# A change to a kernel

A Trainium2 kernel in Tile. Each change is traced through the code before it is run; then its result is given, and at the end why.

## The inputs

From the reference program:

~~~python
D_MODEL = 1024
BATCH = 1
SEQ = 512
DEPTH = 2
DEC_BATCH = 1
DEC_SEQ = 256
PAST_LEN = 128
GRID_W = 64
HEAD_DIM = 64
NA_HEADS = 8
NA_WIDTH = NA_HEADS * HEAD_DIM
NA_WIN_H_MAX = 8
NA_WIN_W = 16
GQA_Q_HEADS = 8
GQA_KV_HEADS = 2
GQA_Q_WIDTH = GQA_Q_HEADS * HEAD_DIM
GQA_KV_WIDTH = GQA_KV_HEADS * HEAD_DIM
ROPE_AXIS_DIM = HEAD_DIM // 2
ROPE_THETA = 10000.0
Q_BLOCK = 128
EPS = 1e-6
IN_SPLITS = (NA_WIDTH, NA_WIDTH, NA_WIDTH, NA_WIDTH,
             GQA_Q_WIDTH, GQA_KV_WIDTH, GQA_KV_WIDTH, GQA_Q_WIDTH,
             D_MODEL, D_MODEL)
D_IN = sum(IN_SPLITS)
kernel_name = "hybrid_natten_gqa_axial_encoder"
_drawn_inputs = setup_inputs
def setup_inputs(seed: int = 0) -> dict:
    key = jax.random.key(seed)
    ks = jax.random.split(key, 16)
    f32 = jnp.float32
    d = D_MODEL
    nrm = lambda k, shape: jax.random.normal(k, shape, dtype=f32)
    return {
        "x_prompt": nrm(ks[0], (BATCH, SEQ, d)),
        "x_sample": nrm(ks[1], (DEC_BATCH, DEC_SEQ, d)),
        "c_prompt": nrm(ks[2], (BATCH, d)),
        "c_sample": nrm(ks[3], (DEC_BATCH, d)),
        "norm_g": 1.0 + 0.02 * nrm(ks[4], (DEPTH, d)),
        "w_ada": nrm(ks[5], (DEPTH, d, 3 * d)) * (0.5 * d ** -0.5),
        "b_ada": 0.01 * nrm(ks[6], (DEPTH, 3 * d)),
        "w_in": nrm(ks[7], (DEPTH, d, D_IN)) * d ** -0.5,
        "b_gate": 0.01 * nrm(ks[8], (DEPTH, 2 * d)),
        "rpb": 0.02 * nrm(ks[9], (DEPTH, NA_HEADS, 2 * NA_WIN_H_MAX - 1, 2 * NA_WIN_W - 1)),
        "q_norm_g": 1.0 + 0.02 * nrm(ks[10], (DEPTH, HEAD_DIM)),
        "k_norm_g": 1.0 + 0.02 * nrm(ks[11], (DEPTH, HEAD_DIM)),
        "w_pa": nrm(ks[12], (DEPTH, NA_WIDTH, d)) * NA_WIDTH ** -0.5,
        "w_pb": nrm(ks[13], (DEPTH, GQA_Q_WIDTH, d)) * GQA_Q_WIDTH ** -0.5,
        "w_out": nrm(ks[14], (DEPTH, d, d)) * d ** -0.5,
        "final_g": 1.0 + 0.02 * nrm(ks[15], (d,)),
    }
def setup_inputs(seed=0):
    import zlib
    import numpy as np
    out = dict(_drawn_inputs(seed))
    spreads = {}
    factors = {'norm_g': 8.0,
     'b_ada': 8.0,
     'b_gate': 8.0,
     'rpb': 8.0,
     'q_norm_g': 8.0,
     'k_norm_g': 8.0,
     'final_g': 2.847}
    for name, (base, spread) in spreads.items():
        noise = np.random.default_rng([zlib.crc32(name.encode()), seed]).standard_normal(out[name].shape)
        drawn = base * np.exp(spread * noise) if base else spread * noise
        out[name] = __import__('jax').numpy.asarray(drawn.astype(out[name].dtype))
    for name, factor in factors.items():
        out[name] = (out[name] * factor).astype(out[name].dtype)
    return out
~~~

## The kernel

This version passes the check below. Parts that the changes do not touch are left out, as marked.

~~~python
from contextlib import ExitStack
import concourse.bass as bass
import concourse.tile as tile
from concourse import mybir
from concourse._compat import with_exitstack
F32 = mybir.dt.float32
F32R = mybir.dt.float32r
BF16 = mybir.dt.bfloat16
I32 = mybir.dt.int32
AF = mybir.ActivationFunctionType
ALU = mybir.AluOpType
AX = mybir.AxisListType
D = 1024
KC = 8
NP = 512
NS = 256
NT = NP + NS
DEPTH = 2
EPS = 1e-6
NGEN = 24
RPB_LEN = 1184
SC = dict(
# ... lines 23 to 29 stand in the diff
    RQ=31,
    QF=4,
    QT=10,
    QTT=2,
    QS=5,
    QST=13,
    KF=5,
    KT=14,
    SGQ=16,
    RG=83,
    SR0=90,
    SR1=40,
    AHS=3,
    TL=3,
    DP=5,
    DPE=4,
)
SIDE = ((0, 2), (1, 1), (1, 0), (1, 2))
@with_exitstack
def trunk(ctx: ExitStack, tc: tile.TileContext, xT, xq, wst, wad, wsd, vec, gain, trig, mask, eye, rpb, yT):
    nc = tc.nc
    A, V, G, T, S = nc.scalar, nc.vector, nc.gpsimd, nc.tensor, nc.sync
    const = ctx.enter_context(tc.tile_pool(name="const", bufs=1))
    hidp = ctx.enter_context(tc.tile_pool(name="hidp", bufs=1))
    wp = ctx.enter_context(tc.tile_pool(name="wp", bufs=2))
    vp = ctx.enter_context(tc.tile_pool(name="vp", bufs=2))
    genp = ctx.enter_context(tc.tile_pool(name="genp", bufs=1))
    ppool = ctx.enter_context(tc.tile_pool(name="ppool", bufs=4))
    ptp = ctx.enter_context(tc.tile_pool(name="ptp", bufs=2))
    up = ctx.enter_context(tc.tile_pool(name="up", bufs=1))
    bmp = ctx.enter_context(tc.tile_pool(name="bmp", bufs=2))
    smp = ctx.enter_context(tc.tile_pool(name="smp", bufs=6))
    drp = ctx.enter_context(tc.tile_pool(name="drp", bufs=1, space=bass.MemoryType.DRAM))
    ps_acc = ctx.enter_context(tc.tile_pool(name="ps_acc", bufs=3, space=bass.MemoryType.PSUM))
    ps_s = ctx.enter_context(tc.tile_pool(name="ps_s", bufs=2, space=bass.MemoryType.PSUM))
    ps_t = ctx.enter_context(tc.tile_pool(name="ps_t", bufs=2, space=bass.MemoryType.PSUM))
    ps_o = ctx.enter_context(tc.tile_pool(name="ps_o", bufs=1, space=bass.MemoryType.PSUM))
    ident = const.tile([128, 128], F32, name="ident")
    ones = const.tile([128, 128], F32, name="ones")
    masks = const.tile([128, 4, 256], BF16, name="masks")
    vecs = const.tile([128, 120], F32, name="vecs")
    cst = const.tile([128, 128], F32R, name="cst")
    c32 = const.tile([128, 8, 32], F32, name="c32")
    csil = const.tile([128, 3, 16], F32, name="csil")
    ada_t = {}
    for l in range(DEPTH):
        for k in ("a", "shift", "gate"):
            ada_t[l, k] = const.tile([128, 8, 2], F32, name=f"ada_{k}{l}")
    bgh = const.tile([128, 32], F32, name="bgh")
    bhalf = const.tile([128, 16], F32, name="bhalf")
    sel = const.tile([128, 4], F32, name="sel")
    eps = const.tile([128, 1], F32, name="eps")
    scrap = const.tile([128, 1], F32, name="scrap")
    onehot = const.tile([128, 19], F32R, name="onehot")
    def v_c():
        return vecs[:, 0:16]
    def v_ng(l):
        return vecs[:, 16 + 8 * l:24 + 8 * l]
    def v_bada(l, s):
        o = 32 + 24 * l + 8 * s
        return vecs[:, o:o + 8]
    v_fg = vecs[:, 112:120]
    def pitch(ap):
        return ap.ap[0]
    def mm(out, lhsT, rhs, start, stop):
        T.matmul(out=out, lhsT=lhsT, rhs=rhs, start=start, stop=stop, skip_group_check=True)
    free = [f"g{i}" for i in range(NGEN)]
    owner = {}
    def galloc(shape, dtype, name):
        tag = free.pop(0)
        t = genp.tile(shape, dtype, tag=tag, name=name)
        owner[id(t)] = (tag, t)
        return t
    def gfree(t):
        tag, _ = owner.pop(id(t))
        free.append(tag)
    step_no = [0]
    later = {}
    slots = []
    credit = [0.0]
# ... lines 110 to 117 left out
        for fn in later.pop(step_no[0], []):
            fn()
    def slot_one():
        for fn in slots.pop(0):
# ... lines 122 to 144 left out
        for fn in side.pop(0):
# ... lines 146 to 171 left out
    def split_one(now=True):
        low_all()
        if done_split[0] >= len(splits):
            return
        name, k = splits[done_split[0]]
        i = done_split[0]
        w_load(i + 1)
        hi = wp.tile([128, 1024], F32R, tag="whi", name="whi", bufs=4)
        lo = wp.tile([128, 1024], F32R, tag="wlo", name="wlo", bufs=4)
        wts.setdefault(name, []).append((hi, lo))
        r = raws.pop(i)
        A.activation(out=hi, in_=r, func=AF.Copy)
        done_split[0] += 1
        def low():
            key = f"{name[0]}{name[2] if len(name) > 2 else ''}{k}"
            eng = G if key in SC["PW"] and (name[1] or name[0] != "va") else V
            eng.tensor_sub(out=lo, in0=r, in1=hi.bitcast(F32))
            if i > 1:
                w_load(i + 3)
        lows.append(low)
        if now:
            low_all()
    lows = []
    def low_all():
        while lows:
            lows.pop(0)()
    def need_split(name):
        a, n = chunk_of[name]
        while done_split[0] < a + n:
            split_one()
        low_all()
    def need_unit(name, k):
        while done_split[0] <= chunk_of[name][0] + k:
            split_one()
        low_all()
# ... lines 207 to 209 left out
    def ahead(name):
        a, n = chunk_of[name]
        nxt = a + n
        if done_split[0] <= nxt + 1 and done_split[0] >= nxt and nxt < len(splits):
            nm = splits[nxt][0]
            nn = chunk_of[nm][1]
            if done_split[0] < nxt + nn:
                split_one(False)
                defer(2, low_all)
    hid = {}
    RNG = ((0, NP), (NP, NS))
    def hid_t(l, g, k, x, rb, st, own=False):
        n = RNG[g][1]
        t1 = x if own else galloc([128, n], F32, "t1")
        V.scalar_tensor_tensor(out=t1, in0=x, scalar=ada_t[l, "a"][:, k, g:g + 1],
                               in1=rb, op0=ALU.mult, op1=ALU.mult)
        st[k] = t1
    def hid_hi(l, g, k, st):
# ... lines 228 to 230 left out
        A.activation(out=hi, in_=st[k], func=AF.Identity, bias=ada_t[l, "shift"][:, k, g:g + 1])
        hid[g, k] = (hi, lo)
    def hid_lo(l, g, k, st):
        t1 = st.pop(k)
        hi, lo = hid[g, k]
        V.scalar_tensor_tensor(out=lo, in0=t1, scalar=ada_t[l, "shift"][:, k, g:g + 1],
                               in1=hi.bitcast(F32), op0=ALU.add, op1=ALU.subtract)
        if id(t1) in owner:
            gfree(t1)
    def hid_chain(l, g, xs):
        cell = {}
        st = {}
        out = rms_chain(g, cell)
# ... lines 244 to 255 left out
    def out_chain(g, xs):
        cell = {}
        o, n = RNG[g]
        out = rms_chain(g, cell)
        def piece(k):
            y = galloc([128, n], F32, "y")
            V.scalar_tensor_tensor(out=y, in0=xs[g][k], scalar=v_fg[:, k:k + 1],
                                   in1=cell["rb"], op0=ALU.mult, op1=ALU.mult)
# ... lines 264 to 274 left out
    def sumsq_add(k, x, g, late=False, eng=V):
        o, n = RNG[g]
        if k == 0:
            a = galloc([128, n], F32, "ssq")
            ssq[g] = a
            A.activation(out=a, in_=x, func=AF.Square)
        else:
            q = galloc([128, n], F32, "sq")
            A.activation(out=q, in_=x, func=AF.Square)
            def add():
                eng.tensor_add(out=ssq[g], in0=ssq[g], in1=q)
                gfree(q)
            if late:
                defer(1, add)
            else:
                add()
    def newton_parts(x, n):
        y = smp.tile([128, n], F32, tag=f"ny{n}", name="ny", bufs=1)
        a = smp.tile([128, n], F32, tag=f"na{n}", name="na", bufs=1)
        def first():
            V.tensor_scalar(out=y.bitcast(I32), in0=x.bitcast(I32), scalar1=1, scalar2=None,
                            op0=ALU.logical_shift_right)
            V.tensor_scalar(out=y.bitcast(I32), in0=y.bitcast(I32), scalar1=-1, scalar2=0x5F3759DF,
                            op0=ALU.mult, op1=ALU.add)
        def refine():
            V.scalar_tensor_tensor(out=a, in0=y, scalar=-0.5, in1=y, op0=ALU.mult, op1=ALU.mult)
            V.tensor_mul(out=a, in0=a, in1=x)
            V.scalar_tensor_tensor(out=y, in0=a, scalar=1.5, in1=y, op0=ALU.add, op1=ALU.mult)
# ... lines 303 to 305 left out
        for fn in parts:
            fn()
        return y
    def rms_chain(g, cell):
        o, n = RNG[g]
        nt = n // 128
        def a_():
            acc = ssq.pop(g)
            ps = ps_t.tile([128, nt], F32, tag="t", name="ssps")
            for i in range(nt):
                mm(ps[:, i:i + 1], acc[:, 128 * i:128 * i + 128], ones[:, 0:1], i == 0, i == nt - 1)
            gfree(acc)
            cell["ps"] = ps
        def b_():
            ms = smp.tile([128, nt], F32, tag="ms", name="ms")
            V.tensor_scalar(out=ms, in0=cell["ps"], scalar1=1.0 / D, scalar2=EPS, op0=ALU.mult, op1=ALU.add)
            cell["r"] = newton(ms, nt)
        def c_():
            rb = ps_s.tile([128, n], F32, tag="s", name="rb")
            r = cell["r"]
            for i in range(nt):
                mm(rb[:, 128 * i:128 * i + 128], r[:, i:i + 1].to_broadcast([128, 128]), ident, i == 0, i == nt - 1)
            cell["rb"] = rb
        return [[a_], [b_], [], [c_]]
    def ada_fin(l, sec, i, pt, n=2):
# ... lines 331 to 336 left out
        elif sec == 1:
            src = smp.tile([128, n, 2], F32, tag=f"adasum{n}", name="adasum")
            V.tensor_add(out=src, in0=pt, in1=b)
            gg = v_ng(l)[:, sl].unsqueeze(2).to_broadcast([128, n, 2])
            V.scalar_tensor_tensor(out=dst, in0=src, scalar=1.0, in1=gg, op0=ALU.add, op1=ALU.mult)
        else:
            bh = bhalf[:, 8 * l + n * i:8 * l + n * i + n].unsqueeze(2).to_broadcast([128, n, 2])
            V.scalar_tensor_tensor(out=dst, in0=pt, scalar=0.5, in1=bh, op0=ALU.mult, op1=ALU.add)
    def ada_rows(acc):
        rows = smp.tile([128, 256], F32, tag="otmp", name="rows", bufs=1)
        A.activation(out=rows, in_=acc, func=AF.Copy)
# ... lines 348 to 353 left out
    def ada_side(groups, ahead_):
# ... lines 355 to 363 left out
        def add(n, u):
            h, kc = divmod(u, KC)
            r = raw.pop((n, u))
            for g in range(2):
                c = csil[:, 2, 2 * kc + g:2 * kc + g + 1]
                if kc == 0:
                    acc[n, h, g] = galloc([128, 512], F32, "adaacc")
                    V.tensor_scalar(out=acc[n, h, g], in0=r, scalar1=c, scalar2=None, op0=ALU.mult)
                else:
                    V.scalar_tensor_tensor(out=acc[n, h, g], in0=r, scalar=c, in1=acc[n, h, g],
                                           op0=ALU.mult, op1=ALU.add)
        def parts(n, h):
            for g in range(2):
# ... lines 377 to 379 left out
                A.activation(out=hi, in_=a, func=AF.Copy)
# ... lines 381 to 392 left out
        def to_rows(grp):
            rows = smp.tile([128, NP], F32, tag="otmp", name="arows", bufs=1)
            A.activation(out=rows[0:4 * len(grp), :], in_=cell[grp][0:4 * len(grp), :], func=AF.Copy)
# ... lines 396 to 409 left out
        for grp in groups:
            for n in grp:
                for u in range(16):
# ... lines 413 to 415 left out
                    at(k, lambda n=n, u=u: add(n, u))
# ... lines 417 to 456 left out
    def wide_pass(name, groups, evac, alloc, first=True):
        for n, tiles in enumerate(groups):
            cur = {}
            for q in range(4):
                for j, i in enumerate(tiles):
                    def f(q=q, j=j, i=i, n=n, tiles=tiles, cur=cur):
# ... lines 463 to 469 left out
                        if j == len(tiles) - 1:
                            if n == 0 and first and q < 2 and done_split[0] <= chunk_of[name][0] + q + 2:
                                split_one(False)
                                defer(1, low_all)
# ... lines 474 to 477 left out
    def feat_chunk(name, src, nk, evac, ksteps=2, groups=(0, 1), keep=False, sep=False, late=False):
        cur = {}
        per = ksteps
        def mms(out, m, g, k, st):
# ... lines 482 to 488 left out
            ms = slice(128 * m, 128 * m + 128)
            mm(out, hi[:, ms], xh[:, sl], st, False)
            mm(out, hi[:, ms], xl[:, sl], False, False)
            mm(out, lo[:, ms], xh[:, sl], False, k == nk - 1)
# ... lines 493 to 527 left out
    def evac_v(t, acc):
# ... lines 529 to 531 left out
        for i in range(2):
# ... lines 533 to 537 left out
            A.activation(out=hi_o, in_=src, func=AF.Copy)
# ... lines 539 to 557 left out
    def evac_q(Q, hp, src, sl, fold=False, scale=0.125):
# ... lines 559 to 566 left out
        for s, a, b in pieces:
# ... lines 568 to 571 left out
            A.activation(out=h, in_=s, func=AF.Copy, scale=scale)
            defer(1, lambda h=h, lo=lo, s=s: V.scalar_tensor_tensor(
                out=lo, in0=s, scalar=scale, in1=h.bitcast(F32), op0=ALU.mult, op1=ALU.subtract))
    def evac_k(Kh, Kl, hp, src, sl):
# ... lines 576 to 578 left out
        A.activation(out=h, in_=src[p0:p0 + 64], func=AF.Copy)
        A.activation(out=Kh[p1:p1 + 64, sl], in_=src[p0:p0 + 64], func=AF.Copy)
# ... lines 581 to 584 left out
    def evac_o1(hp, op, n):
        p0 = 64 * hp
        p1 = 64 - p0
        tmp = smp.tile([128, NP], F32, tag="otmp", name="otmp", bufs=1)
        A.activation(out=tmp[p0:p0 + 64, 0:n], in_=op[p1:p1 + 64, 0:n], func=AF.Copy, scale=0.5)
        return tmp
    def evac_o2(dst, hp, op, tmp, o, n):
        p0 = 64 * hp
        V.scalar_tensor_tensor(out=dst[p0:p0 + 64, o:o + n], in0=op[p0:p0 + 64, 0:n], scalar=0.5,
                               in1=tmp[p0:p0 + 64, 0:n], op0=ALU.mult, op1=ALU.add)
    def evac_pt1(t):
        h = ptp.tile([128, 2, 256], F32R, tag="pth", name="pth")
        A.activation(out=h, in_=t, func=AF.Copy)
# ... lines 598 to 600 left out
        V.tensor_sub(out=lo, in0=t, in1=h.bitcast(F32))
        return h, lo
    def bm_build(l, h):
# ... lines 604 to 613 left out
        def add(o, mk, u, r):
            G.tensor_tensor(out=o.rearrange("p (c r) -> p c r", r=r), in0=u,
                            in1=mk.rearrange("p (c r) -> p c r", r=r), op=ALU.add)
        add(bm[:, 0, :], masks[:, 0, :], pv(0, 32), 8)
        add(bm[:, 1, 0:128], masks[:, 1, 0:128], pv(8, 16), 8)
        add(bm[:, 1, 128:256], masks[:, 1, 128:256], pv(8, 16), 8)
        add(bm[:, 2, 0:160], masks[:, 2, 0:160], sv(8, 40), 4)
        G.tensor_copy(out=bm[:, 2, 160:256], in_=masks[:, 2, 160:256])
        add(bm[:, 3, 96:256], masks[:, 3, 96:256], sv(0, 40), 4)
        G.tensor_copy(out=bm[:, 3, 0:96], in_=masks[:, 3, 0:96])
        return bm
    def na_slots(l, h, base, Q, Kh, Kl, v4, dst, on_done, first):
# ... lines 626 to 647 left out
        def bias_max(u):
            sp = st.pop(("s", u))
            P = ppool.tile([128, 2, 256], F32, tag="p", name="p")
            ss = smp.tile([128, 8], F32, tag="ss", name="ss")
            bm = st["bm"]
            for j in range(2):
                bi = (1, 0, 0, 0, 2, 3)[2 * u + j]
                V.tensor_tensor_reduce(out=P[:, j, :], in0=sp[:, j, :], in1=bm[:, bi, :], scale=-1.0,
                                       scalar=3e38, op0=ALU.add, op1=ALU.min, accum_out=ss[:, j:j + 1])
            st["p", u] = (P, ss)
        def exps(u):
            P, ss = st["p", u]
            for j in range(2):
                A.activation(out=P[:, j, :], in_=P[:, j, :], func=AF.Exp, scale=-1.0,
                             bias=ss[:, j:j + 1], accum_out=ss[:, 2 + j:3 + j])
        def norm(u):
            P, ss = st["p", u]
            V.reciprocal(out=ss[:, 4:6], in_=ss[:, 2:4])
            if roping[0]:
                for j in range(2):
                    V.tensor_scalar(out=P[:, j, :], in0=P[:, j, :], scalar1=ss[:, 4 + j:5 + j], scalar2=None,
                                    op0=ALU.mult)
# ... lines 670 to 745 left out
    def gqa_slots(base, h, vg, dst, on_done):
# ... lines 747 to 768 left out
        def rowmax(i):
            sp = st["s", i]
            ss = smp.tile([128, 8], F32, tag="ss", name="gss")
# ... lines 772 to 777 left out
        def exps(i):
            sp, ss = st["s", i]
            P = ppool.tile([128, 512], F32, tag="p", name="gp")
            if i < 4:
                A.activation(out=P, in_=sp, func=AF.Exp, bias=ss[:, 0:1], accum_out=ss[:, 2:3])
            else:
                for j in range(2):
                    A.activation(out=P[:, 256 * j:256 * j + 256], in_=sp[:, 256 * j:256 * j + 256], func=AF.Exp,
                                 bias=ss[:, j:j + 1], accum_out=ss[:, 2 + j:3 + j])
            st["p", i] = P
        def norm(i):
            _, ss = st.pop(("s", i))
            P = st["p", i]
            n = 1 if i < 4 else 2
            w = 512 // n
            V.reciprocal(out=ss[:, 4:4 + n], in_=ss[:, 2:2 + n])
            pv_ = P.rearrange("p (a b) -> p a b", a=n)
            G.tensor_mul(out=pv_, in0=pv_, in1=ss[:, 4:4 + n].unsqueeze(2).to_broadcast([128, n, w]))
        def trans(half, w):
            t = ps_t.tile([128, 2, 256], F32, tag="t", name="gtp")
            for q in range(2):
                for j in range(2):
                    if half < 2:
                        b = 2 * w + q
                        src = st["p", 2 * half + j][:, 128 * b:128 * b + 128]
                    else:
                        src = st["p", 4][:, 256 * j + 128 * q:256 * j + 128 * q + 128]
                    T.transpose(t[:, q, 128 * j:128 * j + 128], src, ident)
            st["t", half, w] = t
        def ev(half, w):
            st["pt", half, w] = evac_pt1(st["t", half, w])
        def el(half, w):
            st["pt", half, w] = evac_pt2(st.pop(("t", half, w)), st["pt", half, w])
        def pv(half):
            o = ps_o.tile([128, NP], F32, tag="o", name="go")
            nb = 4 if half < 2 else 2
            n = 0
            for b in range(nb):
                for pt in st["pt", half, b // 2]:
                    mm(o[:, 0:256], vg[:, (b if half < 2 else 4 + b), vi, :], pt[:, b % 2, :], n == 0, n == 2 * nb - 1)
                    n += 1
            st["o", half] = o
        def o1(half):
            st["tmp"] = evac_o1(hp, st["o", half], 256)
        def o2(half):
            evac_o2(dst[h // 2], hp, st.pop(("o", half)), st.pop("tmp"), 256 * half, 256)
        for i, k in enumerate((0, 2, 4, 6, 8)):
            at(k, lambda i=i: scores(i))
            at(k + 1, lambda i=i: rowmax(i))
            at(k + 2, lambda i=i: exps(i))
            at(k + 3, lambda i=i: norm(i))
        at(9, on_done)
        for k, hw in ((7, (0, 0)), (8, (0, 1)), (12, (1, 0)), (13, (1, 1)), (17, (2, 0))):
            at(k, lambda hw=hw: trans(*hw))
            at(k + 1, lambda hw=hw: ev(*hw))
            at(k + 2, lambda hw=hw: el(*hw))
        for k, half in ((12, 0), (17, 1), (21, 2)):
            at(k, lambda half=half: pv(half))
            at(k + 1, lambda half=half: o1(half))
            at(k + 2, lambda half=half: o2(half))
    bms = {}
    roping = [False]
    GQ = []
    GK = []
    slots_abs = []
    def push_slots(upto=None):
        n = len(slots_abs) if upto is None else min(upto, len(slots_abs))
        while pushed[0] < n:
            slots.append(slots_abs[pushed[0]])
            pushed[0] += 1
    pushed = [0]
    order = []
    for l in range(DEPTH):
        order += [("va", l)]
        order += [("pair", l, p) for p in range(4)]
        order += [("qb", l), ("kvb", l)]
        order += [("za", l, 0), ("za", l, 1)]
        for i in range(4):
            order += [("ga", l, i), ("pa", l, i)]
        order += [("zb", l, 0), ("zb", l, 1)]
        for i in range(4):
            order += [("gb", l, i), ("pb", l, i)]
        order += [("wo", l, i) for i in range(4)] + [("wor", l, i) for i in range(2)]
    for nm in order:
        plan_chunk(nm, 1 if nm[0] in ("pa", "pb") else 4 if nm[0] in WIDE else 2)
    assert pos[0] == n_half, (pos[0], n_half)
    todo = list(order)
    def nxt(name):
        assert todo.pop(0) == name, name
    with tc.manual_schedule():
        S.dma_start(out=vecs, in_=vec)
        A.dma_start(out=ident, in_=eye)
        V.memset(ones, 1.0)
        V.memset(cst.bitcast(F32), 0.0)
        V.memset(c32, 0.0)
        c32s = galloc([128, 8, 32], F32, "c32s")
        G.memset(c32s, 0.0)
# ... lines 875 to 880 stand in the diff
        V.tensor_copy(out=c32[:, :, 0:2], in_=csv)
        V.tensor_copy(out=c32s[:, :, 2:4], in_=csv)
        V.memset(eps, EPS)
        V.memset(onehot.bitcast(F32), 0.0)
        V.tensor_copy(out=onehot[:, 11:12], in_=ones[:, 0:1])
        V.tensor_add(out=sel, in0=ident[:, 0:4], in1=ident[:, 32:36])
        V.tensor_add(out=sel, in0=sel, in1=ident[:, 64:68])
        V.tensor_add(out=sel, in0=sel, in1=ident[:, 96:100])
        for l in range(DEPTH):
            V.tensor_scalar(out=bhalf[:, 8 * l:8 * l + 8], in0=v_bada(l, 2), scalar1=0.5, scalar2=None, op0=ALU.mult)
        V.tensor_scalar(out=bgh, in0=vecs[:, 80:112], scalar1=0.5, scalar2=None, op0=ALU.mult)
        jobs = []
        def job(eng, dur, deps, fn, rank=0.0, at=0.0):
            jobs.append(dict(eng=eng, dur=dur, deps=list(deps), fn=fn, rank=rank, at=at, n=len(jobs)))
            return len(jobs) - 1
        def run_jobs(lag=0.22):
            done, t_free, queue = {}, dict(PE=0.0, ACT=0.0, DVE=0.0, POOL=0.0), list(jobs)
            out = []
            while queue:
                best = None
                for j in queue:
                    if any(d not in done for d in j["deps"]):
                        continue
                    ready = max([j["at"]] + [done[d] + (0.02 if jobs[d]["eng"] == j["eng"] else lag) for d in j["deps"]])
                    start = max(ready, t_free.get(j["eng"], 0.0))
                    key = (start, j["rank"], j["n"])
                    if best is None or key < best[0]:
                        best = key, j
                (start, _, _), j = best
                done[j["n"]] = start + j["dur"]
                if j["eng"] in t_free:
                    t_free[j["eng"]] = start + j["dur"]
                out.append((start, j["n"], j["fn"]))
                queue.remove(j)
            n0, until = SC["WARM"]
            t = 1.2 + 0.43 * min(n0, 9) + 0.227 * max(n0 - 9, 0)
            for j in sorted((j for j in jobs if j["eng"] == "PE"), key=lambda j: done[j["n"]]):
                start = done[j["n"]] - j["dur"]
                while t + 0.5 < min(start, until):
                    out.append((t, -1, lambda: warm(1)))
                    t += 0.3
                t = max(t, done[j["n"]])
            warm(n0)
            for _, _, fn in sorted(out + plan, key=lambda p: p[:2]):
                fn()
        plan = []
        def load_x(k):
            S.dma_start(out=xs[0][k], in_=xT[128 * k:128 * k + 128, 0:NP])
        dma = [0.0]
        def load(units, fn):
            t = SC["T0"] + SC["U"] * dma[0]
            dma[0] += units
            plan.append((t - SC["LA"], -1, fn))
            return t + SC["U"] * units
        quarter = {}
        def q_load(sec, k):
            raw = galloc([128, 2, 256], F32, "adaraw")
            S.dma_start(out=raw, in_=wad[sec, k])
            quarter[sec, k] = raw
        acc_of = {}
        def q_mul(sec, k):
            i, q = divmod(k, 4)
            if q == 1:
                pool, tag = (ps_s, "s") if sec else (ps_t, "t")
                acc_of[sec, i] = pool.tile([128, 256], F32, tag=tag, name="adap")
            acc = acc_of[sec, i]
            raw = [quarter.pop((sec, k - 1)), quarter.pop((sec, k))]
            for g in range(4):
                mm(acc[32 * g:32 * g + 32, :], c32[:, 2 * q - 2 + g, :], raw[g // 2][:, g % 2, :], q == 1, q == 3)
            for t_ in raw:
                gfree(t_)
        rows_of = {}
        def c_rows(sec, i):
            rows_of[sec, i] = ada_rows(acc_of.pop((sec, i)))
        def c_col(sec, i):
            rows_of[sec, i] = ada_col(rows_of[sec, i])
        def c_fin(sec, i):
            ada_fin(0, sec, i, rows_of.pop((sec, i)))
        jfin, jrow = {}, {}
        last_fin = []
        first_q = []
        def q_plan(sec, i):
            deps = [jrow[sec, i - 1]] if i else []
            for k in range(4 * i, 4 * i + 4):
                t = load(1, lambda k=k: q_load(sec, k))
                if k % 2:
                    m = job("PE", 0.6, deps, lambda k=k: q_mul(sec, k), 0, t)
# ... lines 968 to 970 left out
            jrow[sec, i] = job("ACT", 0.4, [m], lambda: c_rows(sec, i), 0)
            c = job("PE", 0.5, [jrow[sec, i]] + last_fin, lambda: c_col(sec, i), 0)
            jfin[sec, i] = job("DVE", 0.4, [c], lambda: c_fin(sec, i), 0)
            last_fin[:] = [jfin[sec, i]]
        def both(i, ks):
            def fn():
                if ks[0] == (1, 4 * i + 1):
                    acc_of[i] = ps_s.tile([128, 256], F32, tag="s", name="adap")
                for sec, kk in ks:
                    q = kk % 4
                    raw = [quarter.pop((sec, kk - 1)), quarter.pop((sec, kk))]
                    for g in range(4):
                        mm(acc_of[i][32 * g:32 * g + 32, :], (c32 if sec else c32s)[:, 2 * q - 2 + g, :],
                           raw[g // 2][:, g % 2, :], sec == 1 and q == 1, sec == 0 and q == 3)
                    for t_ in raw:
                        gfree(t_)
            return fn
        def q_both(i):
            ts = []
            for sec in (1, 0):
                for kk in range(4 * i, 4 * i + 4):
                    ts.append(load(1, lambda sec=sec, kk=kk: q_load(sec, kk)))
            prev = [jrow[s, i - 1] for s in (1, 0)]
            pieces = [(sec, kk) for sec in (1, 0) for kk in (4 * i + 1, 4 * i + 3)]
            if i == 1:
                m = job("PE", 1.1, prev, both(i, pieces[:2]), 0, ts[3])
                m = job("PE", 1.1, [m], both(i, pieces[2:]), 0, ts[7])
            else:
                m = job("PE", 2.0, prev, both(i, pieces), 0, ts[7])
            cell = {}
            def rows():
                cell["r"] = galloc([128, 256], F32, "rows")
                A.activation(out=cell["r"], in_=acc_of.pop(i), func=AF.Copy)
            def columns():
                cell["t"] = ps_t.tile([128, 2, 4], F32, tag="t", name="adat")
                for m in range(2):
                    mm(cell["t"][:, m, :], cell["r"][:, 128 * m:128 * m + 128], sel, m == 0, m == 1)
                gfree(cell.pop("r"))
            def fins():
                for sec in (1, 0):
                    o = 0 if sec else 2
                    ada_fin(0, sec, i, cell["t"][:, :, o:o + 2])
            jrow[1, i] = jrow[0, i] = job("ACT", 0.4, [m], rows, 0)
            c = job("PE", 0.5, [jrow[1, i]] + last_fin, columns, 0)
            jfin[1, i] = jfin[0, i] = job("DVE", 0.65, [c], fins, 0)
            last_fin[:] = [jfin[0, i]]
        tu = {}
        tx = [load(1, lambda k=k: load_x(k)) for k in range(KC)]
        txs = []
        for i in range(4):
            if i:
                q_both(i)
            else:
                for sec in (1, 0):
                    q_plan(sec, i)
            if i == 3:
                for j in range(3):
                    w = min(3, KC - 3 * j)
                    t = load(w / 2, lambda j=j, w=w: S.dma_start(out=x_s[j][:, 0:w, :], in_=xq[:, 3 * j:3 * j + w, :]))
                    txs += [t] * w
            tu[i] = load(2, lambda i=i: w_load(i + 1))
        load(1, lambda: S.dma_start(out=masks, in_=mask))
        hcell, hst = {}, {}
        sq = {}
        def square(g, k):
            sq[g, k] = galloc([128, RNG[g][1]], F32, "sq")
            A.activation(out=sq[g, k], in_=xs[g][k], func=AF.Square)
        def sq_add(g, k, base, eng):
            eng.tensor_add(out=sq[g, base], in0=sq[g, base], in1=sq[g, k])
            gfree(sq.pop((g, k)))
        def sq_sum(k, first, last):
            if first:
                hcell["ps"] = ps_acc.tile([128, 4], F32, tag="acc", name="ssps")
            for i in range(4):
                mm(hcell["ps"][:, i:i + 1], sq[0, k][:, 128 * i:128 * i + 128], ones[:, 0:1],
                   first and i == 0, last and i == 3)
            gfree(sq.pop((0, k)))
        js = [job("ACT", 0.63, [], lambda k=k: square(0, k), 1, tx[k]) for k in range(KC)]
        ja = js[0]
        for k in range(1, KC - 1):
            ja = job("DVE", 0.85, [ja, js[k]], lambda k=k: sq_add(0, k, 0, V), 1)
        jsum = [job("PE", 0.95, [js[-1]], lambda: sq_sum(KC - 1, True, False), 0)]
        jsum.append(job("PE", 0.95, [ja, jsum[0]], lambda: sq_sum(0, False, True), 0))
# ... lines 1054 to 1060 stand in the diff
        for i in range(4):
            h = job("ACT", 1.05, [], lambda: split_one(False), 1.5 + 2 * i, tu[i])
            jlo[i] = job("DVE", 1.33, [h], low_all, 1.5 + 2 * i)
        va_steps = va_prompt(0)
        jva = []
        for k in range(KC):
            t = job("DVE", 0.74, [jrb, jfin[1, k // 2]], lambda k=k: hid_t(0, 0, k, xs[0][k], hcell["rb"], hst, True), 1 + k)
            h = job("ACT", 0.71, [t, jfin[0, k // 2]], lambda k=k: hid_hi(0, 0, k, hst), 1 + k)
            lo = job("DVE", 0.8, [h], lambda k=k: hid_lo(0, 0, k, hst), 1 + k)
            for h in range(2):
                jva.append(job("PE", 1.42, [lo, jlo[k // 2]] + jva[-1:] + ([jsum[-1]] if not k else []),
                               lambda n=2 * k + h: step(va_steps[n]), 2 + k, 16.0))
        scell, sst = {}, {}
        jadd = []
        for k in range(KC):
            j = job("ACT", 0.36, [], lambda k=k: square(1, k), 12, txs[k])
            if k:
                jadd = [job("DVE", 0.45, [j] + jadd, lambda k=k: sq_add(1, k, 0, V), 12)]
            else:
                jadd = [j]
        def sample_sum():
            ssq[1] = sq.pop((1, 0))
            sums[0][0]()
        sums = [p for p in rms_chain(1, scell) if p]
        j = job("PE", 0.4, jadd + [jfin[0, 3], jfin[1, 3], jva[-6]], sample_sum, 0)
        for (fn,), (eng, dur) in zip(sums[1:], (("DVE", 2.4), ("PE", 0.5))):
            j = job(eng, dur, [j], fn, 9)
        for k in range(KC):
            t = job("DVE", 0.47, [j], lambda k=k: hid_t(0, 1, k, xs[1][k], scell["rb"], sst, True), 12 + k)
            h = job("ACT", 0.5, [t], lambda k=k: hid_hi(0, 1, k, sst), 12 + k)
            job("DVE", 0.48, [h], lambda k=k: hid_lo(0, 1, k, sst), 12 + k)
        junk = ps_acc.tile([128, NP], F32, tag="acc", name="junk")
        bank = {"junk": junk}
        def warm(n):
            for _ in range(int(n)):
                mm(bank["junk"], cst, cst.unsqueeze(1).to_broadcast([128, 4, 128]), True, True)
        run_jobs()
        gfree(c32s)
        xd = None
        for l in range(DEPTH):
            nxt(("va", l))
            if l:
                for n, fn in enumerate(va_prompt(l)):
                    if n in (0, 2):
                        split_one(False)
                        defer(1, low_all)
                    step(fn)
                while chain:
                    for fn in chain.pop(0):
                        fn()
            for t_ in x_s:
                gfree(t_)
            va_sample(l)
            flush_later()
            oa = {}
            slots_abs.clear()
            pushed[0] = 0
            slot_base = 0
            rate[0] = 16 / SC["RN"]
            bms[l, 0] = bm_build(l, 0)
            for p in range(4):
                nxt(("pair", l, p))
                Qs = [galloc([128, NT], F32R, "Q") for _ in range(2)]
                Khs = [galloc([128, NT], F32R, "Kh") for _ in range(2)]
                Kls = [galloc([128, NT], F32R, "Kl") for _ in range(2)]
                def evp(m, g, ps, Qs=Qs, Khs=Khs, Kls=Kls):
                    o, n = RNG[g]
                    def one(hp):
                        if m == 0:
                            evac_q(Qs[hp], hp, ps, slice(o, o + n), fold=g == 0)
                        else:
                            evac_k(Khs[hp], Kls[hp], hp, ps, slice(o, o + n))
                    one(0)
                    if g == 0:
                        defer(1, lambda: one(1))
                    else:
                        one(1)
                feat_chunk(("pair", l, p), hid, KC, evp)
                oa[p] = galloc([128, NT], F32, "oa")
                for hp in range(2):
                    h = 2 * p + hp
                    def dn(hp=hp, Qs=Qs, Khs=Khs, Kls=Kls):
                        gfree(Qs[hp])
                        gfree(Khs[hp])
                        gfree(Kls[hp])
                    na_slots(l, h, slot_base, Qs[hp], Khs[hp], Kls[hp], v4s[h // 4], oa[p], dn, False)
# ... lines 1147 to 1168 left out
            def rope_part(src, tab, r, ss):
                n, nh = src.shape[1], src.shape[2]
                sq = galloc([128, n, nh, 64], F32, "rsq")
                A.activation(out=sq, in_=src, func=AF.Square)
                A.activation(out=r, in_=src, func=AF.Copy)
                def part2():
                    V.tensor_reduce(out=ss, in_=sq, axis=AX.X, op=ALU.add)
# ... lines 1176 to 1186 left out
            def roots_of(ss):
                n, nh = ss.shape[1], ss.shape[2]
                y, parts = newton_parts(ss.rearrange("p t h -> p (t h)"), n * nh)
                V.tensor_scalar(out=ss, in0=ss, scalar1=1.0 / 64, scalar2=EPS, op0=ALU.mult, op1=ALU.add)
# ... lines 1191 to 1209 left out
            qss = smp.tile([128, 6, 8], F32, tag="qss8", name="qss", bufs=1)
# ... lines 1211 to 1251 left out
            kss = smp.tile([128, 6, 2], F32, tag="qss2", name="qss", bufs=1)
            vg = vp.tile([128, 6, 4, 128], F32R, tag="v", name="vg")
            def kv_evac(b, acc):
# ... lines 1255 to 1260 left out
                for e in range(2):
                    hi = bass.AP(base.tensor, base.offset + 192 * e, [pp, [512, 2], [256, 2], [1, 64]])
                    lo = bass.AP(base.tensor, base.offset + 64 + 64 * e, [pp, [512, 2], [256, 2], [1, 64]])
                    A.activation(out=hi, in_=src, func=AF.Copy)
# ... lines 1265 to 1282 left out
            def ktr(g, e):
# ... lines 1284 to 1290 left out
                A.activation(out=hi, in_=t, func=AF.Copy)
# ... lines 1292 to 1298 left out
            def zev(m, o, zt, chunk, ps, g):
# ... lines 1300 to 1305 left out
                A.activation(out=z[:, sl], in_=ps, func=AF.Tanh, scale=0.5)
                def z1():
                    V.scalar_tensor_tensor(out=z[:, sl], in0=z[:, sl], scalar=1.0, in1=ps, op0=ALU.add, op1=ALU.mult)
# ... lines 1309 to 1312 left out
                def z3():
                    if g == 0:
                        oaz[k] = (galloc([128, NT], F32R, "zh"), galloc([128, NT], F32R, "zl"))
                    A.activation(out=oaz[k][0][:, sl], in_=z[:, sl], func=AF.Copy)
# ... lines 1317 to 1323 left out
            def zchunk(kind, o):
                for i in range(2):
                    nxt((kind, l, i))
                    zt = {}
                    feat_chunk((kind, l, i), hid, KC, lambda m, g, ps, zt=zt, i=i: zev(m, o, zt, i, ps, g))
# ... lines 1329 to 1355 left out
            for br, (gk, pk) in enumerate((("ga", "pa"), ("gb", "pb"))):
# ... lines 1357 to 1364 left out
                for i in range(4):
                    nxt((gk, l, i))
                    ths = {}
                    def gev(m, g, ps, i=i, ths=ths, br=br):
# ... lines 1369 to 1372 left out
                        A.activation(out=ths[m][:, c:c + n], in_=ps, func=AF.Tanh, scale=0.5,
                                     bias=bgh[:, bc:bc + 1])
                    feat_chunk((gk, l, i), hid, KC, gev)
                    nxt((pk, l, i))
                    def yev(m, g, ps, i=i, ths=ths, br=br):
# ... lines 1378 to 1381 left out
                        V.scalar_tensor_tensor(out=t[:, sl], in0=t[:, sl], scalar=1.0, in1=ps,
                                               op0=ALU.add, op1=ALU.mult)
# ... lines 1384 to 1390 left out
                        def m2():
# ... lines 1392 to 1406 left out
                            A.activation(out=merged[k][0][:, sl], in_=t[:, sl], func=AF.Copy)
# ... lines 1408 to 1420 left out
            xdn = drp.tile([D, NT], F32, name=f"xd{l}")
# ... lines 1422 to 1433 left out
            def wev(m, g, ps, i):
                c, n = RNG[g]
                k = 2 * i + m
                V.scalar_tensor_tensor(out=xn[g][k], in0=ps, scalar=ada_t[l, "gate"][:, k, g:g + 1],
                                       in1=res[k, g], op0=ALU.mult, op1=ALU.add)
# ... lines 1439 to 1447 left out
            def end_square(n, k):
                q = galloc([128, NS], F32, "sq")
                A.activation(out=q, in_=xn[1][k], func=AF.Square)
                A.activation(out=xn[1][k], in_=xn[1][k], func=AF.Copy, scale=v_fg[:, k:k + 1])
                def add():
# ... lines 1453 to 1458 left out
                else:
                    defer(1, add)
            def end_sum(key):
                if "ps" not in end:
                    end["ps"] = ps_t.tile([128, 2], F32, tag="t", name="ssps")
                q = end.pop(key)
                for i in range(2):
                    mm(end["ps"][:, i:i + 1], q[:, 128 * i:128 * i + 128], ones[:, 0:1],
                       key == "sq" and i == 0, key == KC - 1 and i == 1)
                gfree(q)
            def end_rows():
                ms, y, a = [smp.tile([128, 2], F32, tag=f"end{i}", name=f"end{i}", bufs=1) for i in range(3)]
                A.activation(out=y, in_=end["ps"], func=AF.Sqrt, scale=1.0 / D, bias=eps)
                V.tensor_scalar(out=ms, in0=end["ps"], scalar1=1.0 / D, scalar2=EPS, op0=ALU.mult, op1=ALU.add)
                V.reciprocal(out=y, in_=y)
                V.scalar_tensor_tensor(out=a, in0=y, scalar=-0.5, in1=y, op0=ALU.mult, op1=ALU.mult)
                V.tensor_mul(out=a, in0=a, in1=ms)
                V.scalar_tensor_tensor(out=y, in0=a, scalar=1.5, in1=y, op0=ALU.add, op1=ALU.mult)
# ... lines 1477 to 1480 left out
                A.activation(out=rs, in_=rb, func=AF.Copy)
                for k0, n, eng, queue in ((0, 1, V, S), (1, 1, V, A), (2, 1, V, S), (7, 1, G, A), (3, 2, V, S),
                                          (5, 2, V, A)):
                    yo = galloc([128, n, NS], F32, "y")
                    for k in range(n):
                        eng.tensor_mul(out=yo[:, k, :], in0=xn[1][k0 + k], in1=rs if eng is G else rb)
                    queue.dma_start(out=yT[128 * k0:128 * (k0 + n), NP:NT].rearrange("(a p) n -> p a n", p=128), in_=yo)
                    gfree(yo)
            for i in range(4):
                nxt(("wo", l, i))
                feat_chunk(("wo", l, i), merged, KC, lambda m, g, ps, i=i: wev(m, g, ps, i), groups=(0,),
# ... lines 1492 to 1495 left out
            if l + 1 == DEPTH:
                A.activation(out=scrap, in_=eps, func=AF.Sqrt)
            for i in (2, 3, 0, 1):
# ... lines 1499 to 1501 left out
                feat_chunk(nm, merged, KC, lambda m, g, ps, i=i: wev(m, g, ps, i), groups=(1,), sep=True)
# ... lines 1503 to 1526 left out
def _layout(inputs):
# ... lines 1528 to 1531 left out
    def to_T(x, rows):
        cols = x.shape[0] // rows
        return x.reshape(rows, cols, D).transpose(1, 0, 2).reshape(rows * cols, D).T
# ... lines 1535 to 1617 left out
def kernel(**inputs):
# ... lines 1619 to 1627 left out
    args.append(nc.dram_tensor("out_y", (D, NT), F32, kind="ExternalOutput").ap())
# ... lines 1629 to 1632 left out
    def back(t, rows):
        cols = t.shape[1] // rows
        return np.ascontiguousarray(t.T.reshape(cols, rows, D).transpose(1, 0, 2).reshape(1, rows * cols, D))
    return back(y[:, :NP], 8), back(y[:, NP:], 4)
~~~

## The check

Each version is built for the chip and then run in the instruction-level simulator with its race detector on. The run must end, and the outputs must be finite and agree with the reference within bounds. A version can fail by a data race, a semaphore race, a deadlock, NaN or inf, wrong values, a read of memory that it has not written, or a refusal by the build. The simulator fills memory that was never written with NaN and refuses most reads of bytes that still belong to an earlier tile. Tile gives a tile its slot at its first write; tiles of one tag take their slots in the order in which the code first writes them, while other ready work may be reordered; a deadlock over slots is found when the kernel is built.

## Change 1, to the kernel above

~~~diff
--- before.py
+++ after.py
@@ -23,7 +23,7 @@
     LA=8.4,
     T0=5.7,
     U=0.68,
-    WARM=(40, 22.0),
+    WARM=(35, 22.0),
     PW=("va3",),
     PSH=3,
     RN=11.6,
@@ -875,6 +875,7 @@
         xs, x_s = x_tiles("x0")
         th, u, cs = csil[:, 0], csil[:, 1], csil[:, 2]
         A.activation(out=th, in_=v_c(), func=AF.Tanh, scale=0.5)
+        A.activation(out=scrap, in_=eps, func=AF.Sqrt)
         V.scalar_tensor_tensor(out=u, in0=th, scalar=1.0, in1=v_c(), op0=ALU.add, op1=ALU.mult)
         V.tensor_scalar(out=cs, in0=u, scalar1=0.5, scalar2=None, op0=ALU.mult)
         csv = cs.rearrange("p (k g) -> p k g", g=2)
@@ -1054,7 +1055,18 @@
         for m in first_q:
             jobs[m]["deps"].append(jsum[-1])
         j = jsum[-1]
-        for (fn,), (eng, dur) in zip([p for p in rms_chain(0, hcell)[1:] if p], (("DVE", 2.4), ("PE", 1.0))):
+        root = [smp.tile([128, 4], F32, tag=f"root{i}", name=f"root{i}", bufs=1) for i in range(3)]
+        hcell["r"] = root[1]
+        def root_a():
+            A.activation(out=root[1], in_=hcell["ps"], func=AF.Sqrt, scale=1.0 / D, bias=eps)
+        def root_v():
+            ms, y, a = root
+            V.tensor_scalar(out=ms, in0=hcell["ps"], scalar1=1.0 / D, scalar2=EPS, op0=ALU.mult, op1=ALU.add)
+            V.reciprocal(out=y, in_=y)
+            V.scalar_tensor_tensor(out=a, in0=y, scalar=-0.5, in1=y, op0=ALU.mult, op1=ALU.mult)
+            V.tensor_mul(out=a, in0=a, in1=ms)
+            V.scalar_tensor_tensor(out=y, in0=a, scalar=1.5, in1=y, op0=ALU.add, op1=ALU.mult)
+        for fn, eng, dur in ((root_a, "ACT", 0.3), (root_v, "DVE", 1.0), (rms_chain(0, hcell)[3][0], "PE", 1.0)):
             j = job(eng, dur, [j], fn, 0)
         jrb = j
         jlo = {}
~~~

### Trace

**1. The hunks.**
- `WARM=(40, 22.0)` becomes `(35, 22.0)`. It alters the count of warm-up matmuls into `junk` (PSUM, pool `ps_acc`, tag "acc") and the starting `t` in `run_jobs`.
- In the preamble, `A.activation(out=scrap, in_=eps, func=AF.Sqrt)` is added after the Tanh into `th`. It touches `scrap` and `eps`, both [128, 1] F32 tiles of the `const` pool (SBUF).
- In the root of the first norm, the `b_` piece of `rms_chain` is replaced for group 0 by `root_a` (ACT) and `root_v` (DVE). There are three new [128, 4] F32 tiles with tags root0, root1 and root2 in `smp`, bufs=1. The job list now names `rms_chain(0, hcell)[3][0]` for PE.

**2. The WARM count.** `n0, until = SC["WARM"]` gives n0=35, so `t = 1.2 + 0.43*9 + 0.227*26 = 10.97`, where 40 gave 1.2 + 3.87 + 7.037 = 12.11. `warm(35)` then issues 35 matmuls with start True and stop True. They read `cst`, which `V.memset(cst.bitcast(F32), 0.0)` wrote earlier in the code, and they write `junk`. Could fewer or more of them change a result? Each targets only `bank["junk"]`, a tile of its own that no printed job reads. The extra `warm(1)` entries may differ in number, and they write the same tile. The bank slot is the one `junk` already had. The count affects time only.

**3. The preamble line: who writes `eps`?** The new line reads `in_=eps` over all 128 partitions. `eps = const.tile([128, 1], F32, name="eps")` only makes the tile; it puts no bytes in it.

The program order inside `tc.manual_schedule()` is as follows:
- DMAs into `vecs` and `ident`
- memsets of `ones`, `cst`, `c32` and `c32s`
- `xs, x_s = x_tiles("x0")`
- Tanh into `th`
- the new Sqrt, reading `eps`
- `V.scalar_tensor_tensor(out=u, ...)`
- `V.tensor_scalar(out=cs, ...)`
- `csv = ...`
- two `V.tensor_copy` into `c32` and `c32s`
- `V.memset(eps, EPS)`

The memset of `eps` therefore stands six statements after the read.

Might an omitted line write it earlier? The listing's lines 875 to 880 are all printed: `xs, x_s`; `th, u, cs`; Tanh; `u`; `cs`; `csv`. That is six lines, all printed, and none writes `eps`. The body of `x_tiles` is not printed. It is called with only a name, and its results are used as x tiles. The printed initialisation of `eps` is the memset below, and it is the only write of `eps` on the page.

**4. Can scheduling rescue that read?** Dependencies are tracked in the order of the code. For the pair (ACT read of `eps`, DVE memset of `eps`), the read comes first, so the edge recorded is write-after-read. The memset waits for the Sqrt, never the other way round. Reordering of ready work must respect that edge, so no schedule puts the value 1e-6 there before the activation. A tile also gets its slot at its first write, and at this read `eps` has had none. Whether the builder refuses the bare access or the simulator reads NaN-filled bytes, the cause is a read of memory that was never written.

Does it matter that `scrap` is thrown away? The output value is unused in printed code, but the check covers the read itself, not only its consequences. The later use, `A.activation(out=scrap, in_=eps, func=AF.Sqrt)` at `l + 1 == DEPTH`, stands long after the memset and is sound; the new copy of that line stands before it.

**5. `root_a`.** `root_a` reads `hcell["ps"]` with `scale=1.0 / D, bias=eps` and writes `root[1]`. It is emitted inside `run_jobs()`, after the `eps` memset in code order, so this read of `eps` is covered. Is `hcell["ps"]` complete? `j = jsum[-1]` is the job `sq_sum(0, False, True)`, which depends on `jsum[0]`, the `first=True` one that allocates the tile. Across the two calls, start is True only for `first and i == 0` and stop only for `last and i == 3`. All four columns accumulate twice, and `root_a` depends on the second call. A pointer bias of [128, 1] in SBUF and a PSUM input are legal for ScalarE.

**6. `root_v`.** `ms, y, a = root` makes y = `root[1]`, the tile ACT wrote. `ms` is computed from the same PSUM bank. The Trainium skill's PSUM page says that even two reads by ScalarE and VectorE of one bank and quadrant collide. Are these ordered? The DVE instruction comes later in code and both touch one tile; Tile serialises same-bank pairs of two engines within a tensor.

Then `reciprocal(out=y, in_=y)` gives 1/sqrt(v). The sequence a = -0.5·y², a·ms, (a + 1.5)·y is one Newton step for the inverse root, applied to ms = v, where v = sum/1024 + 1e-6. One step from a table Sqrt is numerically tight.

**7. The PE step and the name `r`.** `rms_chain` returns `[[a_], [b_], [], [c_]]`, so index [3][0] is `c_`. It reads `cell["r"]`, which `hcell["r"] = root[1]` set before any job runs. It slices `r[:, i:i + 1]` for i=0..3 (nt = 512//128 = 4), matching the [128, 4] shape, and sets `hcell["rb"]`, which `hid_t` reads behind `jrb`. The dependency chain is sum, `root_a`, `root_v`, `c_`. `smp` grows by three [128, 4] tiles of 16 bytes a partition before padding. The pool total cannot be formed from the printed lines, and the growth is small.

**8. Weighing.** The WARM change and the new root chain hold up. The early Sqrt does not: it reads `eps` before `V.memset(eps, EPS)`, in code order and hence on every schedule, close to the start of the kernel. The forecast is that the version stops on a read of unwritten memory. A rival outcome is the same fault reported as NaN on the way in `scrap`, but the unwritten read is met first.

Verdict before the run: it reads memory that it has not written, or goes out of bounds (chance of passing: 4 in 100).

### Result

The version read memory that it had not written, or went out of bounds.

~~~text
RuntimeError: Attempt to read data for sbuf tensor eps_115 (id: 22) accessed memory that's uninitialized
~~~

## Trying a fix

Step 3 found this fault: the message's `eps_115` is the `const` tile `eps`, which the added preamble line `A.activation(out=scrap, in_=eps, func=AF.Sqrt)` reads before `V.memset(eps, EPS)`. A repair can put that write ahead of the read; moving the memset keeps the early Sqrt right behind the Tanh.

~~~diff
--- before.py
+++ after.py
@@ -876,4 +876,5 @@
         th, u, cs = csil[:, 0], csil[:, 1], csil[:, 2]
         A.activation(out=th, in_=v_c(), func=AF.Tanh, scale=0.5)
+        V.memset(eps, EPS)
         A.activation(out=scrap, in_=eps, func=AF.Sqrt)
         V.scalar_tensor_tensor(out=u, in0=th, scalar=1.0, in1=v_c(), op0=ALU.add, op1=ALU.mult)
@@ -882,5 +883,4 @@
         V.tensor_copy(out=c32[:, :, 0:2], in_=csv)
         V.tensor_copy(out=c32s[:, :, 2:4], in_=csv)
-        V.memset(eps, EPS)
         V.memset(onehot.bitcast(F32), 0.0)
         V.tensor_copy(out=onehot[:, 11:12], in_=ones[:, 0:1])
~~~

With the memset first in code order, the Sqrt into `scrap` depends on it and reads 1e-6; `root_a` and the closing Sqrt also come later. The memset needs no input, so its move adds no cycle, and no tile is added. What remains is whatever the first fault hid: an error in the new root is possible. It does not look likely. Chance of passing: 88 in 100.

The patched version passed the check.

The run confirms that writing `eps` ahead of the early Sqrt removes the unwritten read, and that no further fault stops this version in the simulator; the patched version was not run on a chip. The patch cures the fault. It keeps every part of the change; the Sqrt now waits for the memset, which its data requires. The memset could as well stand after `V.memset(ones, 1.0)`. No run tested the WARM count or the new root alone.

## Why change 1 failed

The deciding rule is that most reads, this activation's among them, need a write earlier in code order; it comes from the check's terms and from the way dependencies follow that order. Before the change the printed preamble did not read `eps`; the kernel's printed reads of it, the Sqrt in `end_rows` with `bias=eps` and the Sqrt with `in_=eps`, stand near the end.

On a chip the Sqrt would take whatever bytes lay there and write only `scrap`, which no printed line reads; every later read of `eps` follows the memset. From the code, likely only the checker objects; not run.

The trace in hindsight. Step 3 decided it, by placing the memset six statements below the read and showing that all six lines 875 to 880 are printed; step 4 closed off rescue by reordering. Both hold. The counts hold too: 10.97 and 12.11 for the warm-up, four columns, 16 bytes a partition. Step 4 left open whether the builder or the simulator would object; the message reports the read itself as uninitialized, not a NaN, likely from the simulator. Step 3 rested on the unprinted body of `x_tiles` not writing `eps`, which the message bears out. The trace named no second fault, and none showed. The patched version keeps `root_a`, `root_v`, the early Sqrt and the count of 35, so steps 2 and 5 to 7 are borne out in the simulator, together and not one by one.

To carry over. When a change adds an early use of a constant tile, such as an activation issued only to bring in a table, find the line that fills that tile and check that it stands earlier in the code. An unused result does not excuse the read.
